# A change to a kernel

A Trainium2 kernel in raw Bass. Each change is traced through the code before it is run; then its result is given, and at the end why.

## The inputs

From the reference program:

~~~python
D_MODEL = 1024
BATCH = 1
SEQ = 256
DEPTH = 1
CONV_WIDTH = 512
CONV_KERNEL = 3
N_HEADS = 8
HEAD_DIM = 64
ATTN_WIDTH = N_HEADS * HEAD_DIM
MOBA_BLOCK = 256
MOBA_TOPK = 3
QUERY_CHUNK = 32
N_GROUPS = 4
EXPERTS_PER_GROUP = 8
N_EXPERTS = N_GROUPS * EXPERTS_PER_GROUP
EXPERT_TOPK = 2
D_EXPERT = 256
LN_EPS = 1e-5
IN_COLS = 3 * CONV_WIDTH + 3 * ATTN_WIDTH + 2 * D_MODEL
SPLITS = [CONV_WIDTH, 2 * CONV_WIDTH, 3 * CONV_WIDTH,
          3 * CONV_WIDTH + ATTN_WIDTH, 3 * CONV_WIDTH + 2 * ATTN_WIDTH,
          3 * CONV_WIDTH + 3 * ATTN_WIDTH, 3 * CONV_WIDTH + 3 * ATTN_WIDTH + D_MODEL]
kernel_name = 'hybrid_conv_moba_hmoe'
_drawn_inputs = setup_inputs
def setup_inputs(seed: int = 0) -> dict:
    key = jax.random.key(seed)
    ks = jax.random.split(key, 16)
    beta = (8.0 * DEPTH) ** -0.25
    nrm = lambda k, shape, sc: jax.random.normal(k, shape, jnp.float32) * sc
    ones = lambda n: jnp.ones((n,), jnp.float32)
    col_scale = jnp.concatenate([
        ones(CONV_WIDTH), ones(CONV_WIDTH), beta * ones(CONV_WIDTH),
        ones(ATTN_WIDTH), ones(ATTN_WIDTH), beta * ones(ATTN_WIDTH), ones(2 * D_MODEL)])
    return {
        'x': nrm(ks[0], (BATCH, SEQ, D_MODEL), 1.0),
        'w_in': nrm(ks[1], (DEPTH, D_MODEL, IN_COLS), D_MODEL ** -0.5) * col_scale,
        'conv_w': nrm(ks[2], (DEPTH, CONV_KERNEL, CONV_WIDTH), CONV_KERNEL ** -0.5),
        'w_out_conv': nrm(ks[3], (DEPTH, CONV_WIDTH, D_MODEL), beta * CONV_WIDTH ** -0.5),
        'w_out_attn': nrm(ks[4], (DEPTH, ATTN_WIDTH, D_MODEL), beta * ATTN_WIDTH ** -0.5),
        'w_o': nrm(ks[5], (DEPTH, D_MODEL, D_MODEL), beta * D_MODEL ** -0.5),
        'ln1_g': 1.0 + nrm(ks[6], (DEPTH, D_MODEL), 0.02),
        'ln1_b': nrm(ks[7], (DEPTH, D_MODEL), 0.02),
        'w_router_group': nrm(ks[8], (DEPTH, D_MODEL, N_GROUPS), D_MODEL ** -0.5),
        'w_router_expert': nrm(ks[9], (DEPTH, D_MODEL, N_EXPERTS), D_MODEL ** -0.5),
        'w_gate': nrm(ks[10], (DEPTH, N_EXPERTS, D_MODEL, D_EXPERT), beta * D_MODEL ** -0.5),
        'w_up': nrm(ks[11], (DEPTH, N_EXPERTS, D_MODEL, D_EXPERT), beta * D_MODEL ** -0.5),
        'w_down': nrm(ks[12], (DEPTH, N_EXPERTS, D_EXPERT, D_MODEL), beta * D_EXPERT ** -0.5),
        'ln2_g': 1.0 + nrm(ks[13], (DEPTH, D_MODEL), 0.02),
        'ln2_b': nrm(ks[14], (DEPTH, D_MODEL), 0.02),
    }
def setup_inputs(seed=0):
    import zlib
    import numpy as np
    out = dict(_drawn_inputs(seed))
    spreads = {}
    factors = {'ln1_b': 2.755, 'ln2_g': 7.51, 'ln2_b': 7.873, 'ln1_g': 2.675}
    for name, (base, spread) in spreads.items():
        noise = np.random.default_rng([zlib.crc32(name.encode()), seed]).standard_normal(out[name].shape)
        drawn = base * np.exp(spread * noise) if base else spread * noise
        out[name] = __import__('jax').numpy.asarray(drawn.astype(out[name].dtype))
    for name, factor in factors.items():
        out[name] = (out[name] * factor).astype(out[name].dtype)
    return out
~~~

## The kernel

This version passes the check below. Parts that the changes do not touch are left out, as marked.

~~~python
import numpy as np
import concourse.bass as bass
from concourse import mybir
from contextlib import ExitStack
F32 = mybir.dt.float32
F32R = mybir.dt.float32r
BF16 = mybir.dt.bfloat16
I32 = mybir.dt.int32
ALU = mybir.AluOpType
ACT = mybir.ActivationFunctionType
AX = mybir.AxisListType
P = 128
SEQ, DM = 256, 1024
TT = SEQ // P
KC = DM // P
CW, AW = 512, 512
CC = CW // P
NH, HD = 8, 64
NG, EPG, DE = 4, 8, 256
NE = NG * EPG
FC = DE // P
QE = 4
NQ = NE // QE
SLOTS = P // QE
NL = NG + NE
EPS = 1e-5
ALPHA = 2.0 ** 0.25
SCALE = HD ** -0.5
MASKED = -1e30
MAX_ROUNDS = NQ + TT * SEQ // SLOTS
N_CONSTS = 11
N_SMALL = 16 * 7
FAR = 1000000
COL_B, COL_C, COL_X, COL_Q, COL_K, COL_V = (CW * i for i in range(6))
COL_GA = 3 * CW + 3 * AW
COL_GB = COL_GA + DM
GRP = 2 * P
NRAW, NSPL = 2, 4
HALF = 512
X1_PARTS = TT
Y_PIECES = ((4, 0, HALF), (5, HALF, HALF + HALF // 2), (6, HALF + HALF // 2, DM))
NY = len(Y_PIECES)
WARM_X, WARM_UNIT, WARM_NORM = 4, 4, 4
WARM_ROUND = 4, 3
WARM_LAST = 2, 4, 6
WARM_ROUTE = 9
KHALF = KC // 2
KPARTS = ((0, 2), (2, KHALF), (KHALF, KC))
XG_BANK = 4, 7, 5
GATE_PARTS = KPARTS
NK = len(KPARTS)
def hybrid_block(nc, x, w_in, conv_w, w_out_conv, w_out_attn, w_o, ln1_g, ln1_b,
                 w_router_group, w_router_expert, w_gate, w_up, w_down, ln2_g, ln2_b, out):
    x_v = x[0, :, :].rearrange("(t p) d -> p t d", p=P)
    out_v = out[0, :, :].rearrange("(t p) d -> p t d", p=P)
    win_v = w_in[0, :, :].rearrange("(p k) c -> p k c", k=KC)
# ... lines 57 to 68 left out
    with ctx:
        def sb(name, shape, dt=F32, where=ctx):
            return where.enter_context(nc.sbuf_tensor(name, shape, dt))
        def sem(name):
            return ctx.enter_context(nc.semaphore(name))
# ... lines 74 to 90 left out
        gcol = sb("gcol", [P, KC])
        bcol = sb("bcol", [P, KC])
# ... lines 93 to 161 left out
        xg = sb("xg", [P, KC, P], where=xg_scope)
        xg_scope.close()
        h_scope = ExitStack()
        hs = sb("hs", [P, DE], where=h_scope)
        sb("h_gap", [P, DM - DE - FC * P], where=h_scope)
        hT = sb("hT", [P, FC, P], where=h_scope)
        h_scope.close()
        ys = sb("ys", [P, DM])
        comb_scope = ExitStack()
        hot = sb("hot", [P, TT, 2, NE], where=comb_scope)
        part = sb("part", [P, TT, NE], where=comb_scope)
        share = sb("share", [P, 2, TT, NG + 1], where=comb_scope)
        comb_scope.close()
        sg_scope = ExitStack()
        sg = sb("sg", [P, DE], where=sg_scope)
        sg_scope.close()
# ... lines 178 to 184 left out
        x1p = sb("x1p", [P, TT, KC, P])
# ... lines 186 to 197 left out
        rt = sb("rt", [P, 4, TT, NL], where=rt_scope)
        top = sb("top", [P, TT, 8], where=rt_scope)
        top_id = sb("top_id", [P, TT, 8], mybir.dt.uint32, rt_scope)
        passed = sb("passed", [P, MAX_ROUNDS + 1, NQ], where=rt_scope)
        chosen = sb("chosen", [P, TT, NE], BF16, rt_scope)
# ... lines 203 to 205 left out
        before = sb("before", [P, P], BF16, route_scope)
        ones_b = sb("ones_b", [P, P], BF16, route_scope)
        zeros_b = sb("zeros_b", [P, P], BF16, route_scope)
        expert_id = sb("expert_id", [P, NE], mybir.dt.uint32, route_scope)
# ... lines 210 to 213 left out
        both = sb("both", [P, NL], where=route_scope)
        route_scope.close()
        rt_scope.close()
        offs_scope.close()
        dn_r = sb("dn_r", [P, FC, DM])
        bank = [ctx.enter_context(nc.psum_tensor(f"bank{i}", [P, HALF], F32)) for i in range(8)]
        gu = [gu0, gu1]
        raw = [raw0, raw1]
        yt = [yt0, yt1]
        dn_early = [dn_z, dn_o, dn_x, dn_r]
        NE_EARLY = len(dn_early)
        result = gu0[:, 0, 0, :, :].rearrange("p k c -> p (k c)").rearrange("p (t d) -> p t d", t=TT)
        spare = gu0[:, 0, 1, :, :].rearrange("p k c -> p (k c)")
# ... lines 227 to 290 left out
        parts_ps = sem("parts_ps")
        lT_done = sem("lT_done")
        logit_ps = sem("logit_ps")
        gexp_in = sem("gexp_in")
        gexp_done = sem("gexp_done")
        routed = sem("routed")
        offs_read = sem("offs_read")
        rank_ps = sem("rank_ps")
        rank_read = sem("rank_read")
        rounds_done = sem("rounds_done")
        quads_done = sem("quads_done")
        y_link = sem("y_link")
        rstd2_done = sem("rstd2_done")
# ... lines 304 to 312 left out
        xg_ps = sem("xg_ps")
        xg_a = sem("xg_a")
        xg_v = sem("xg_v")
# ... lines 316 to 328 left out
        NA = len(phase_a)
        PB = NA + len(lead)
        JP = KC // 2
        START = {"q": COL_Q, "k": COL_K, "v": COL_V, "cc": COL_C, "cx": COL_X, "cb": COL_B,
# ... lines 333 to 336 left out
        UNITS = 2 * len(sequence)
        U0 = 2 * PB
        UPJ = 8
        APART_AT = P // 2
        AHEAD = NSPL - 2
        UA = 12
        LAST_PROBS = UA + 3 * CC
        assert UPJ % NSPL == 0 and UNITS == U0 + UPJ * (JP - 1) + 2
        def unit(n):
            return sequence[n // 2][0], 2 * sequence[n // 2][1] + n % 2
        def evacuated(n):
            mine = ("q", "k", "v", "cc")
            on_act = unit(n)[0] in mine
            return on_act, sum((unit(m)[0] in mine) == on_act for m in range(n + 1))
        block = ctx.enter_context(nc.Block())
        @block.sync
        def _(sp):
            def load_pair(slot, kind, idx, first=False):
                s = raw_in[slot]
                dst = raw[slot][:, :].rearrange("p (k c) -> p k c", k=KC)
# ... lines 357 to 369 left out
            def load_gu(h, q, experts=range(QE), parts=range(2)):
                for c in parts:
                    for e in experts:
                        sp.dma_start(gu[h][:, e, c, :, :],
                                     (wg_v, wu_v)[c][:, bass.ds(q * QE + e, 1), :, :]).then_inc(gu_in[h], 16)
            def load_dn_early(i, rows=slice(0, FC)):
                sp.dma_start(dn_early[i][:, rows, :], wd_v[:, QE + i, rows, :]).then_inc(dn_early_in, 16)
            def load_dn_one(q, e):
                sp.dma_start(dn[:, bass.ds(e, 1), :, :],
                             wd_v[:, bass.ds(q * QE + e, 1), :, :]).then_inc(dn_in[q % 2], 16)
            def load_dn(q):
                for e in range(QE):
                    load_dn_one(q, e)
            def load_dn_cols(i, q):
                _, lo, hi = Y_PIECES[i]
                if i == 0:
                    for j in range(FC):
                        sp.dma_start(dn[:, :, j, lo:hi],
                                     wd_v[:, q * QE:(q + 1) * QE, j, lo:hi]).then_inc(dn_left_in[j], 16)
                    sp.dma_start(dn[:, :, 0, hi:DM],
                                 wd_v[:, q * QE:(q + 1) * QE, 0, hi:DM]).then_inc(dn_first_rows_in, 16)
                else:
                    sp.dma_start(dn[:, :, 1, lo:hi],
                                 wd_v[:, q * QE:(q + 1) * QE, 1, lo:hi]).then_inc(dn_cols_in[i], 16)
            def load_last_gu(c):
                for e in range(QE):
                    for i in range(2 if c and e == QE - 1 else 1):
                        ks = slice(i * KHALF, (i + 1) * KHALF) if c and e == QE - 1 else slice(0, KC)
                        sp.dma_start(gu[(NQ - 1) % 2][:, e, c, ks, :],
                                     (wg_v, wu_v)[c][:, (NQ - 1) * QE + e, ks, :]
                                     ).then_inc(last_up_end if i else last_gu_in[c][e], 16)
            for t in range(TT):
                sp.dma_start(x1[:, t, :], x_v[:, t, :]).then_inc(x_in[t], 16)
# ... lines 403 to 444 left out
            sp.wait_ge(x1p_done, TT)
            load_gu(1, 1, [0], parts=[0])
            def through(q):
                return sp.value_load(bounds[0:1, bass.ds(q, 1)], min_val=1, max_val=MAX_ROUNDS)
            sp.wait_ge(rounds_done, 1)
            over = through(1)
            sp.wait_ge(quads_done, 1)
            load_dn_early(3, slice(1, FC))
            for i, (lo, hi) in enumerate(GATE_PARTS):
                ks = slice(lo, hi)
                sp.wait_ge(gate_ps[i], over)
                sp.dma_start(gu0[:, :, 0, ks, :], wg_v[:, 2 * QE:3 * QE, ks, :]).then_inc(gate2_in, 16)
            sp.wait_ge(gu_ps, over)
            load_gu(0, 2, parts=[1])
            sp.wait_ge(y_ps, NY * over)
            load_dn(2)
            sp.wait_ge(gu_ps, through(2))
            load_gu(1, 3, parts=[0])
            sp.wait_ge(y_ps, NY * through(2))
# ... lines 464 to 487 left out
        def _(pool):
            linked = [0]
            def link(ins):
                linked[0] += 1
                ins.then_inc(pool_link, 1)
                pool.wait_ge(pool_link, linked[0])
            def const(ins):
                ins.then_inc(consts, 1)
            link(pool.memset(ident[:, :], 0.0))
            pool.affine_select(out=ident[:, :], in_=ident[:, :], compare_op=ALU.not_equal, fill=1.0,
# ... lines 498 to 552 left out
        def _(act):
            def high(n, j=None):
                pair, s, more = n // 2, n % NSPL, 0 if j is None else j
                if n % 2 == 0:
                    act.wait_ge(raw_in[pair % NRAW], more * 16 * UPJ // NRAW
                                + 32 * (pair // NRAW + (pair % NRAW > 0)))
                if n >= NSPL:
                    by_pair = n % 2 == 0 and unit(n - NSPL)[0] == "v"
                    act.wait_ge(unit_done, more * UPJ + n - NSPL + 1 + by_pair)
                act.activation(wh[:, s, :].rearrange("p (k c) -> p k c", k=KC),
                               raw[pair % NRAW][:, :].rearrange("p (k c) -> p k c", k=KC)
                               [:, :, n % 2 * P:(n % 2 + 1) * P], ACT.Copy).then_inc(hi_done, 1)
# ... lines 565 to 586 left out
            def x_high(b):
                t, g = b // 2, b % 2
                act.wait_ge(xT_ps, b + 1)
                act.activation(xh[:, g * KHALF:(g + 1) * KHALF, t * P:(t + 1) * P],
                               bank[b][:, :].rearrange("p (k s) -> p k s", k=KHALF),
                               ACT.Copy).then_inc(xh_done, 1)
            def gates(done, halves=range(2)):
                for m in halves:
                    act.wait_ge(unit_done, done + m + 1)
                    act.activation(sig[:, m, :], bank[4 + m][:, :], ACT.Sigmoid).then_inc(sig_done, 1)
            for b in range(2 * TT):
                x_high(b)
            for n in range(2):
                for h in range(2):
                    act.wait_ge(first_in[h], 16)
                    ks = slice(h * KC // 2, (h + 1) * KC // 2)
                    ins = act.activation(wh[:, n, :].rearrange("p (k c) -> p k c", k=KC)[:, ks, :],
                                         raw0[:, :].rearrange("p (k c) -> p k c", k=KC)
                                         [:, ks, n * P:(n + 1) * P], ACT.Copy)
                    ins.then_inc(hi_done if h else first_hi, 1)
            for n in range(U0):
                kind, c = unit(n)
# ... lines 609 to 616 left out
                if kind == "q":
                    act.activation(qT[:, c, :], src, ACT.Copy, scale=SCALE).then_inc(evac_a, 1)
                elif kind == "k":
                    act.activation(kT[:, c, :], src, ACT.Copy).then_inc(evac_a, 1)
# ... lines 621 to 638 left out
            def y_high(j, m):
                act.wait_ge(y_done, 2 * j + m + 1)
                act.wait_ge(unit_done, UPJ * j + U0 + m - 1)
                act.activation(yh[:, m, :], yt[m][:, :], ACT.Copy).then_inc(yh_done, 1)
# ... lines 643 to 662 left out
            act.wait_ge(neg_mean_done, 1)
            for t in range(TT):
                act.wait_ge(z_sb[t], 2)
                act.activation(x1p[:, t, :, :], zx[:, t, :].rearrange("q (p k) -> q k p", k=KC), ACT.Identity,
                               scale=rstd[:, t:t + 1], bias=neg_mean[:, t:t + 1]).then_inc(x1p_done, 1)
            def take_gathered(n):
                for i in range(NK - 1):
                    act.wait_ge(xg_ps, NK * n - (NK - 1) + i)
                    lo = KPARTS[i][0]
                    for k in range(*KPARTS[i]):
                        act.activation(xg[:, k, :], bank[XG_BANK[i]][:, (k - lo) * P:(k - lo + 1) * P], ACT.Identity,
                                       scale=gcol[:, k:k + 1], bias=bcol[:, k:k + 1]).then_inc(xg_a, 1)
            def compute(n):
                act.wait_ge(gate_ps[-1], n)
                act.activation(sg[:, :], bank[6][:, 0:DE], ACT.Sigmoid).then_inc(sg_done, 1)
                act.wait_ge(hT_ps, n)
                act.activation(hT[:, :, :], bank[4][:, 0:SEQ].rearrange("p (j s) -> p j s", j=FC),
                               ACT.Copy).then_inc(hT_done, 1)
                act.wait_ge(put_ps, n)
                act.wait_ge(bank_free[6], n + 1)
                act.activation(put[:, :], bank[7][:, SEQ:2 * SEQ], ACT.Copy).then_inc(put_done, 1)
                for i in (0, 2):
                    b, lo, hi = Y_PIECES[i]
                    act.wait_ge(y_ps, NY * n - (NY - 1) + i)
                    act.activation(ys[:, lo:hi], bank[b][:, 0:hi - lo], ACT.Copy).then_inc(y_taken[i], 1)
            act.wait_ge(gexp_in, 1)
            act.activation(e_out, e_in, ACT.Exp).then_inc(gexp_done, 1)
# ... lines 690 to 697 left out
            for t in range(TT):
                act.wait_ge(rstd2_done, t + 1)
                act.activation(by_rstd[:, t, :], ident[:, :], ACT.Copy, scale=rstd[:, t:t + 1]).then_inc(diag_done, 1)
                if t == 0:
                    act.wait_ge(diag_done, 1)
                    act.activation(by_mean[:, 0, :], by_rstd[:, 0, :], ACT.Copy,
                                   scale=moments[:, 0, 0:1]).then_inc(diag_done, 1)
            for t, b in enumerate((4, 7)):
                act.wait_ge(normed_ps[t], 1)
# ... lines 707 to 710 left out
        def _(dve):
            linked = [0]
            def link(ins):
                linked[0] += 1
                ins.then_inc(dve_link, 1)
                dve.wait_ge(dve_link, linked[0])
            def low(n, j=None):
                pair, s, more = n // 2, n % NSPL, 0 if j is None else j
                dve.wait_ge(hi_done, more * UPJ + n + 1)
                dve.tensor_tensor(wl[:, s, :].rearrange("p (k c) -> p k c", k=KC),
                                  raw[pair % NRAW][:, :].rearrange("p (k c) -> p k c", k=KC)
                                  [:, :, n % 2 * P:(n % 2 + 1) * P],
                                  wh[:, s, :].bitcast(F32).rearrange("p (k c) -> p k c", k=KC),
                                  ALU.subtract).then_inc(lo_done, 1)
            def attention(i):
                c = i // 3
                if i % 3 == 0 and c < CC:
                    for j in range(2):
# ... lines 729 to 731 left out
                        dve.scalar_tensor_tensor(
                            sc[:, j, :, :], dist[:, :, :], float(2.0 ** (-8.0 * (2 * c + j + 1) / NH)),
                            bank[j][:, 0:3 * P].rearrange("p (b k) -> p b k", b=3),
                            ALU.mult, ALU.add).then_inc(score_sb, 1)
                    for j in range(2):
                        dve.wait_ge(score_sb, 2 * c + j + 1)
# ... lines 738 to 753 left out
            def x_low(b):
                t, g = b // 2, b % 2
                ks, cols = slice(g * KHALF, (g + 1) * KHALF), slice(t * P, (t + 1) * P)
                dve.wait_ge(xh_done, b + 1)
                dve.tensor_tensor(xl[:, ks, cols], bank[b][:, :].rearrange("p (k s) -> p k s", k=KHALF),
                                  xh[:, ks, cols].bitcast(F32), ALU.subtract).then_inc(xl_done, 1)
# ... lines 760 to 773 left out
            def scale_router():
                dve.wait_ge(consts, N_CONSTS)
                dve.wait_ge(small_in, N_SMALL)
                dve.tensor_tensor(both[:, :], ident[:, 0:NL], ident[:, APART_AT:APART_AT + NL], ALU.add)
                for v, cols in ((wrg, slice(0, NG)), (wre, slice(NG, NL))):
                    for w, o in ((gcol, 0), (bcol, NL)):
                        ins = dve.tensor_tensor(wr[:, :, o + cols.start:o + cols.stop], v[:, :, :],
                                                w[:, :].unsqueeze(2).to_broadcast([P, KC, cols.stop - cols.start]),
                                                ALU.mult)
                link(ins)
                dve.tensor_reduce(rsum_b[:, :], wr[:, :, :].rearrange("p k c -> p c k"), AX.X,
                                  ALU.add).then_inc(wrb_done, 1)
# ... lines 786 to 818 left out
            def y_chunk(j, m, done):
                dve.wait_ge(unit_done, done + m + 1)
                dve.wait_ge(sig_done, 2 * j + m + 1)
                dve.tensor_tensor(sig[:, m, :], sig[:, m, :], bank[6 + m][:, :],
                                  ALU.mult).then_inc(y_link, 1)
                dve.wait_ge(y_link, 2 * j + m + 1)
                dve.tensor_tensor(yt[m][:, :], sig[:, m, 0:SEQ], sig[:, m, SEQ:2 * SEQ],
                                  ALU.add).then_inc(y_done, 1)
            def y_low(j, m):
                dve.wait_ge(yh_done, 2 * j + m + 1)
                dve.tensor_tensor(yl[:, m, :], yt[m][:, :], yh[:, m, :].bitcast(F32),
                                  ALU.subtract).then_inc(yl_done, 1)
            for m in range(2):
                y_chunk(0, m, U0 - 2)
            def add_x(t, h):
                dve.wait_ge(unit_done, U0 + UPJ)
                dve.scalar_tensor_tensor(bank[2 * t + h][:, :], x1[:, t, h * HALF:(h + 1) * HALF], ALPHA,
                                         bank[2 * t + h][:, :], ALU.mult, ALU.add).then_inc(seeded, 1)
            for j in range(JP - 1):
                for i in range(UPJ):
# ... lines 839 to 847 left out
            def variance(t):
                link(dve.bn_aggr(moments[:, t, :], stats[:, t, :, :]))
                dve.tensor_scalar(moments[:, t, 1:2], moments[:, t, 1:2], EPS, None,
                                  ALU.add).then_inc(moment_done, 1)
            dve.wait_ge(bias_ps, 1)
            dve.tensor_copy(rsum_b[:, :], bank[4][:, 0:2 * NL]).then_inc(bias_read, 1)
# ... lines 854 to 862 left out
            def take_parts(t):
                dve.wait_ge(parts_ps, t + 1)
                dve.tensor_copy(lT[:, t, :], bank[4 + t][:, 0:P]).then_inc(lT_done, 1)
# ... lines 866 to 873 left out
            def over(v, n):
                return v.unsqueeze(2).to_broadcast([P, TT, n])
            def first_max(v, key, n, top, eq, hot, scratch, op=ALU.is_equal):
                link(dve.tensor_reduce(top, v, AX.X, ALU.max))
                for t in range(TT):
                    ins = dve.scalar_tensor_tensor(eq[:, t, :], v[:, t, :], top[:, t:t + 1], key,
                                                   ALU.is_ge, ALU.mult)
                link(ins)
                link(dve.tensor_reduce(scratch, eq, AX.X, ALU.max))
                link(dve.tensor_tensor(hot, eq, over(scratch, n), op))
            logit = rt[:, 0, :, :]
            gl, el = logit[:, :, 0:NG], logit[:, :, NG:NL]
            masked = rt[:, 1, :, 0:NE]
            hot1, hot2, top1, top2 = hot[:, :, 0, :], hot[:, :, 1, :], top[:, :, 0], top[:, :, 1]
            geq, gother = (rt[:, i, :, 0:NG] for i in (2, 3))
            gtop, tmp, gsum, w1, w2 = (rs[:, i, :] for i in range(5))
            dve.wait_ge(logit_ps, 1)
            for t in range(TT):
                ins = dve.scalar_tensor_tensor(logit[:, t, :], bank[4][:, t * NL:(t + 1) * NL],
                                               rstd[:, t:t + 1], offs[:, t, :], ALU.mult, ALU.add
                                               ).then_inc(offs_read, 1)
            dve.wait_ge(offs_read, TT)
            first_max(gl, group_key[:, :], NG, gtop, geq, gother, tmp, ALU.not_equal)
            for t in range(TT):
                ins = dve.scalar_tensor_tensor(masked[:, t, :].rearrange("p (g e) -> p g e", g=NG),
                                               gother[:, t, :].unsqueeze(2).to_broadcast([P, NG, EPG]), MASKED,
                                               el[:, t, :].rearrange("p (g e) -> p g e", g=NG),
                                               ALU.mult, ALU.add)
            link(ins)
            for t in range(TT):
                ins = dve.max(top[:, t, :], masked[:, t, :])
            link(ins)
            for t in range(TT):
                ins = dve.max_index(top_id[:, t, :], top[:, t, :], masked[:, t, :])
            link(ins)
            link(dve.tensor_tensor(hot[:, :, :, :], expert_id[:, :].unsqueeze(1).unsqueeze(1).to_broadcast(
                [P, TT, 2, NE]), top_id[:, :, 0:2].unsqueeze(3).to_broadcast([P, TT, 2, NE]), ALU.is_equal))
            dve.tensor_tensor(chosen[:, :, :], hot1, hot2, ALU.add).then_inc(routed, 1)
            dve.tensor_tensor(e_in[:, :, 0:NG], gl, over(gtop, NG), ALU.subtract)
            dve.tensor_tensor(e_in[:, :, NG], top2, top1, ALU.subtract).then_inc(gexp_in, 1)
            dve.wait_ge(rank_ps, 1)
            ranks = bank[5][:, 0:TT * NE].rearrange("p (t n) -> p t n", t=TT)
            link(dve.scalar_tensor_tensor(rank[:, :, :], ranks, float(FAR), chosen[:, :, :], ALU.add, ALU.mult))
            counts = bank[5][0:1, TT * NE:(TT + 1) * NE].rearrange("p (q e) -> p q e", q=NQ)
            rf, ri = rounds_f[0:1, :, :], rounds_i[0:1, 0, 0:NQ]
            def pick_slots(quad):
                for t in range(TT):
                    dve.tensor_tensor(pick[:, t, :, :],
                                      slot_id[:, :].unsqueeze(1).to_broadcast([P, QE, SLOTS]),
                                      rank[:, t, bass.ds(quad * QE, QE)].unsqueeze(2).to_broadcast(
                                          [P, QE, SLOTS]), ALU.is_equal).then_inc(pick_done, 1)
            pick_slots(0)
            link(dve.tensor_reduce(rf[:, 0, NQ:2 * NQ], counts, AX.X, ALU.max))
            dve.engine_nop().then_inc(rank_read, 1)
            link(dve.tensor_scalar(ri, rf[:, 0, NQ:2 * NQ], float(SLOTS - 1), None, ALU.add))
            link(dve.tensor_scalar(ri, ri, SLOTS.bit_length() - 1, None, ALU.logical_shift_right))
# ... lines 930 to 936 left out
            n_c = MAX_ROUNDS + 1
            link(dve.tensor_tensor(passed[0:1, :, :], round_id[0:1, :].unsqueeze(2).to_broadcast([1, n_c, NQ]),
                                   rf[:, 3, NQ:2 * NQ].unsqueeze(1).to_broadcast([1, n_c, NQ]), ALU.is_ge))
            link(dve.tensor_reduce(quad_f[0:1, :], passed[0:1, :, :], AX.X, ALU.add))
            dve.tensor_scalar(quad_of[0:1, :], quad_f[0:1, :], float(NQ - 1), None, ALU.min).then_inc(quads_done, 1)
            def take_gathered(n):
                dve.wait_ge(xg_ps, NK * n)
                for k in range(KC // 2, KC):
                    dve.tensor_scalar(xg[:, k, :], bank[5][:, k % 4 * P:(k % 4 + 1) * P],
                                      gcol[:, k:k + 1], bcol[:, k:k + 1], ALU.mult, ALU.add).then_inc(xg_v, 1)
            dve.wait_ge(gexp_done, 1)
            link(dve.tensor_reduce(gsum, e_out[:, :, 0:NG], AX.X, ALU.add))
            link(dve.scalar_tensor_tensor(w1, e_out[:, :, NG], 1.0, gsum, ALU.add, ALU.mult))
            link(dve.reciprocal(w1, w1))
            link(dve.tensor_tensor(w2, w1, e_out[:, :, NG], ALU.mult))
            dve.tensor_tensor(comb[:, :, :], hot1, over(w1, NE), ALU.mult)
            link(dve.tensor_tensor(part[:, :, :], hot2, over(w2, NE), ALU.mult))
            link(dve.tensor_tensor(comb[:, :, :], comb[:, :, :], part[:, :, :], ALU.add))
            def weigh_slots(n, quad):
                dve.wait_ge(pick_done, 2 * n)
                for t in range(TT):
                    dve.tensor_tensor(pick[:, t, :, :], pick[:, t, :, :],
                                      comb[:, t, bass.ds(quad * QE, QE)].unsqueeze(2).to_broadcast(
                                          [P, QE, SLOTS]), ALU.mult).then_inc(pickw_done, 1)
                dve.tensor_scalar(rank[:, :, bass.ds(quad * QE, QE)], rank[:, :, bass.ds(quad * QE, QE)],
                                  float(-SLOTS), None, ALU.add).then_inc(round_link, 1)
            def compute(c, coming):
                dve.wait_ge(sg_done, c + 1)
                dve.tensor_tensor(sg[:, :], sg[:, :], bank[6][:, 0:DE],
                                  ALU.mult).then_inc(round_link, 1)
                dve.wait_ge(round_link, 2 * c + 2)
                dve.wait_ge(gu_ps, c + 1)
                dve.tensor_tensor(hs[:, :], sg[:, :], bank[5][:, 0:DE],
                                  ALU.mult).then_inc(bank_free[6], 1)
                dve.wait_ge(put_ps, c + 1)
                pick_slots(coming)
            def take_y(c):
                b, lo, hi = Y_PIECES[1]
                dve.wait_ge(y_ps, NY * c + 2)
                dve.tensor_copy(ys[:, lo:hi], bank[b][:, 0:hi - lo]).then_inc(y_taken[1], 1)
            take_gathered(1)
            weigh_slots(1, 0)
            dve.wait_ge(rounds_done, 1)
            dve.wait_ge(quads_done, 1)
            last = dve.value_load(bounds[0:1, NQ + 1:NQ + 2], min_val=NQ - 1, max_val=MAX_ROUNDS)
            with dve.Fori(0, last) as c:
# ... lines 983 to 990 left out
            dve.tensor_scalar(less_scaled, lng[:, 0:HALF], -1.0, None, ALU.mult)
            dve.wait_ge(added, first + 1)
            dve.bn_stats(stats[:, 0, 0, :], bank[0][:, :])
            take_y(last)
            dve.wait_ge(added, first + TT)
            dve.bn_stats(stats[:, 1, 0, :], bank[2][:, :])
            dve.tensor_tensor(scaled, bank[0][:, :], lng[:, 0:HALF], ALU.mult).then_inc(scaled_done, 1)
            for t in range(TT):
                dve.wait_ge(added, first + TT + (NY - 1) * (t + 1))
                link(dve.bn_stats(stats[:, t, 1, :], bank[2 * t + 1][:, :]))
                variance(t)
            def centre(dst, t, h):
                cols = slice(h * HALF, (h + 1) * HALF)
                return dve.scalar_tensor_tensor(dst, bank[2 * t + h][:, :], moments[:, t, 0:1], lng[:, cols],
                                                ALU.subtract, ALU.mult)
            def finish(t, h):
                cols = slice(h * HALF, (h + 1) * HALF)
                dve.scalar_tensor_tensor(result[:, t, cols], result[:, t, cols], rstd[:, t:t + 1], lnb[:, cols],
                                         ALU.mult, ALU.add).then_inc(result_done[t][h], 1)
            dve.wait_ge(moment_done, 2 * TT)
            link(centre(result[:, 0, HALF:DM], 0, 1))
# ... lines 1012 to 1017 left out
        def _(pe):
            def low_words(n):
                s = n % NSPL
                return (wh[:, s, :].rearrange("p (k c) -> p k c", k=KC),
                        wl[:, s, :].rearrange("p (k c) -> p k c", k=KC))
            def product(dst, n, ks, high_in, low_in):
                h, l = low_words(n)
                for i, k in enumerate(ks):
                    for w, v in ((h, high_in), (h, low_in), (l, high_in)):
                        mm = pe.matmul(dst, w[:, k, :], v[:, i, :], start=(i == 0 and w is h and v is high_in),
                                       stop=(i == len(ks) - 1 and w is l))
                return mm
# ... lines 1030 to 1046 left out
            def late_low_product(dst, n):
                h, l = low_words(n)
                pe.wait_ge(hi_done, n + 1)
                for k in range(KC):
                    for v in (xh, xl):
                        pe.matmul(dst, h[:, k, :], v[:, k, :], start=(k == 0 and v is xh), stop=False)
                pe.wait_ge(lo_done, n + 1)
                for k in range(KC):
                    mm = pe.matmul(dst, l[:, k, :], xh[:, k, :], start=False, stop=(k == KC - 1))
                return mm
            def zero_sums():
                for b in range(2 * TT):
                    mm = pe.matmul(bank[b][:, :], zeros_b[:, :],
                                   zeros_b[:, :].unsqueeze(1).to_broadcast([P, HALF // P, P]),
                                   start=True, stop=True, skip_group_check=True)
                return mm
            def add_residual():
                for t in range(TT):
                    for h in range(2):
                        pe.matmul(bank[2 * t + h][:, :], ident[:, :], x1n[:, t, h * HALF:(h + 1) * HALF],
                                  start=False, stop=True, skip_group_check=True).then_inc(added, 1)
            def branches(n, j, m):
                pe.wait_ge(lo_done, UPJ * j + n + 1)
                if m == 0:
                    pe.wait_ge(ol_done, CC)
                    pe.wait_ge(zl_done, CC)
                product(bank[6 + m][:, 0:SEQ], n, range(CC), zh, zl)
                product(bank[6 + m][:, SEQ:2 * SEQ], n, range(CC, KC), oh, ol).then_inc(unit_done, 1)
# ... lines 1075 to 1110 left out
            def stay_warm(n, b=7):
                for _ in range(n):
                    pe.matmul(bank[b][:, 0:P], ident[:, :], ident[:, :], start=True, stop=True)
# ... lines 1114 to 1197 left out
            def transpose_tile(t):
                pe.wait_ge(z_sb[t], 2)
                for k in range(KC):
                    mm = pe.transpose(bank[4 + 2 * t + k // 4][:, (k % 4) * P:(k % 4 + 1) * P],
                                      zx[:, t, k::KC], ident[:, :])
                    if k % 4 == 3:
                        mm.then_inc(x1T_ps, 1)
            def logit_parts(t):
                for k in range(KC):
                    if t and k % KHALF == 0:
                        pe.wait_ge(bank_free[6 + k // KHALF], 1)
                    at = APART_AT * (k % 2)
                    mm = pe.matmul(bank[4 + t][at:at + NL, 0:P], wr[:, k, 0:NL], x1T[:, k, t * P:(t + 1) * P],
                                   start=(k < 2), stop=(k >= KC - 2), skip_group_check=True)
                mm.then_inc(parts_ps, 1)
            def logits(t):
                pe.wait_ge(lT_done, t + 1)
                return pe.matmul(bank[4][:, t * NL:(t + 1) * NL], lT[:, t, :], both[:, :],
                                 start=True, stop=True, skip_group_check=True)
# ... lines 1217 to 1223 left out
            logits(0)
            logits(1).then_inc(logit_ps, 1)
            pe.wait_ge(moment_done, TT)
            zero_sums()
            stay_warm(WARM_ROUTE)
            pe.wait_ge(routed, 1)
            first, second = chosen[:, 0, :], chosen[:, 1, :]
            pe.matmul(bank[5][:, 0:NE], before[:, :], first, start=True, stop=True)
            pe.matmul(bank[5][:, NE:2 * NE], ones_b[:, :], first, start=True, stop=False)
            pe.matmul(bank[5][:, NE:2 * NE], before[:, :], second, start=False, stop=True)
            pe.matmul(bank[5][:, TT * NE:(TT + 1) * NE], ones_b[:, :], first, start=True, stop=False)
            pe.matmul(bank[5][:, TT * NE:(TT + 1) * NE], ones_b[:, :], second,
                      start=False, stop=True).then_inc(rank_ps, 1)
            def gather(c, parts):
                for i in parts:
                    lo, hi = KPARTS[i]
                    for k in range(lo, hi):
                        for t in range(TT):
                            if k == 0:
                                pe.wait_ge(pick_done, 2 * c + t + 1)
                            mm = pe.matmul(bank[XG_BANK[i]][:, (k - lo) * P:(k - lo + 1) * P], x1p[:, t, k, :],
                                           pick[:, t, :, :].rearrange("p e s -> p (e s)"),
                                           start=(t == 0), stop=(t == TT - 1))
                    mm.then_inc(xg_ps, 1)
            pe.wait_ge(x1p_done, TT)
            def dn_loaded(q):
                if q == 1:
                    pe.wait_ge(dn_early_in, 16 * (NE_EARLY + 1))
                else:
                    pe.wait_ge(dn_in[q % 2], 16 * QE * ((q - q % 2) // 2 + 1 - q % 2))
            def dn_of(q, e):
                if (q, e) == (3, 0):
                    return dn_r
                return dn_early[e] if q == 1 else dn[:, e, :, :]
            def quad(q, first, half, loads, last_quad):
                    w = gu[half]
                    end = pe.alloc_register(f"end{q}")
                    with pe.Fori(first, end) as c:
                        gather(c, range(NK - 1 if q == 0 else NK))
                        pe.wait_ge(bank_free[6], c + 1)
                        if not last_quad:
                            pe.wait_ge(gu_in[half], 16 * QE * (2 * loads - (half == 0 and loads > 1)))
                        if q == 2:
                            pe.wait_ge(gate2_in, 16 * len(GATE_PARTS))
                        for part in range(2):
                            if last_quad:
                                for e in range(QE):
                                    pe.wait_ge(last_gu_in[part][e], 16)
                                    if part and e < QE - 1:
                                        stay_warm(WARM_LAST[e])
                            for k in range(KC):
                                if last_quad and part == 1 and k == KHALF:
                                    pe.wait_ge(last_up_end, 16)
                                if q == 0 and part == 0 and k == KHALF:
                                    pe.wait_ge(rank_read, 1)
                                    gather(c, [NK - 1])
                                if part == 0 and k < KC // 2:
                                    pe.wait_ge(xg_a, KC // 2 * c + k + 1)
                                elif part == 0:
                                    pe.wait_ge(xg_v, KC // 2 * c + k - KC // 2 + 1)
                                for e in range(QE):
                                    g = slice(SLOTS * e, SLOTS * (e + 1))
# ... lines 1286 to 1308 left out
                        pe.wait_ge(hT_done, c + 1)
                        def down(i, rows=range(FC)):
                            b, lo, hi = Y_PIECES[i]
                            if last_quad and i == 0:
                                pe.wait_ge(dn_left_in[rows[0]], 16)
                            elif last_quad:
                                pe.wait_ge(dn_cols_in[i] if FC - 1 in rows else dn_first_rows_in, 16)
                            elif i == 0:
                                dn_loaded(q)
# ... lines 1318 to 1322 left out
                            if FC - 1 in rows:
                                mm.then_inc(y_ps, 1)
                        def scatter(i, tiles=range(TT)):
                            _, lo, hi = Y_PIECES[i]
                            pe.wait_ge(y_taken[i], c + 1)
                            if i == 0:
                                pe.wait_ge(put_done, c + 1)
                            for t in tiles:
                                pe.matmul(bank[2 * t + lo // HALF][:, lo % HALF:lo % HALF + hi - lo],
                                          put[:, t * P:(t + 1) * P], ys[:, lo:hi], start=False, stop=True,
                                          skip_group_check=True).then_inc(added, 1)
# ... lines 1334 to 1369 left out
_INS = ['x', 'w_in', 'conv_w', 'w_out_conv', 'w_out_attn', 'w_o', 'ln1_g', 'ln1_b',
        'w_router_group', 'w_router_expert', 'w_gate', 'w_up', 'w_down', 'ln2_g', 'ln2_b']
def kernel(**inputs):
# ... lines 1373 to 1378 left out
    for name in _INS:
        a = _np.ascontiguousarray(inputs[name])
        arrays[f"in_{name}"] = a
        args.append(nc.dram_tensor(f"in_{name}", a.shape, _mybir.dt.from_np(a.dtype),
                                   kind="ExternalInput").ap())
    args.append(nc.dram_tensor("out_0", (1, SEQ, DM), _mybir.dt.float32, kind="ExternalOutput").ap())
# ... lines 1385 to 1388 left out
~~~

## The check

Each version is built for the chip and then run in the instruction-level simulator with its race detector on. The run must end, and the outputs must be finite and agree with the reference within bounds. A version can fail by a data race, a semaphore race, a deadlock, NaN or inf, wrong values, a read of memory that it has not written, or a refusal by the build. The simulator fills memory that was never written with NaN and refuses most reads of bytes that still belong to an earlier tile.

## Change 1, to the kernel above

~~~diff
--- before.py
+++ after.py
@@ -45,9 +45,8 @@
 WARM_LAST = 2, 4, 6
 WARM_ROUTE = 9
 KHALF = KC // 2
-KPARTS = ((0, 2), (2, KHALF), (KHALF, KC))
-XG_BANK = 4, 7, 5
-GATE_PARTS = KPARTS
+KPARTS = ((0, 1), (1, 2), (2, 3), (3, 4), (4, 5), (5, KC))
+GATE_PARTS = ((0, 2), (2, KHALF), (KHALF, KC))
 NK = len(KPARTS)
 def hybrid_block(nc, x, w_in, conv_w, w_out_conv, w_out_attn, w_o, ln1_g, ln1_b,
                  w_router_group, w_router_expert, w_gate, w_up, w_down, ln2_g, ln2_b, out):
@@ -168,7 +167,7 @@
         h_scope.close()
         ys = sb("ys", [P, DM])
         comb_scope = ExitStack()
-        hot = sb("hot", [P, TT, 2, NE], where=comb_scope)
+        hot = sb("hot", [P, TT, 2, NE], BF16, comb_scope)
         part = sb("part", [P, TT, NE], where=comb_scope)
         share = sb("share", [P, 2, TT, NG + 1], where=comb_scope)
         comb_scope.close()
@@ -217,6 +216,9 @@
         offs_scope.close()
         dn_r = sb("dn_r", [P, FC, DM])
         bank = [ctx.enter_context(nc.psum_tensor(f"bank{i}", [P, HALF], F32)) for i in range(8)]
+        def gathered_at(k):
+            b, at = (4, k) if k < 2 else (7, k - 2) if k < KHALF else (5, k - KHALF)
+            return bank[b][:, at * P:(at + 1) * P]
         gu = [gu0, gu1]
         raw = [raw0, raw1]
         yt = [yt0, yt1]
@@ -294,6 +296,7 @@
         gexp_in = sem("gexp_in")
         gexp_done = sem("gexp_done")
         routed = sem("routed")
+        chosen_done = sem("chosen_done")
         offs_read = sem("offs_read")
         rank_ps = sem("rank_ps")
         rank_read = sem("rank_read")
@@ -448,12 +451,13 @@
                 return sp.value_load(bounds[0:1, bass.ds(q, 1)], min_val=1, max_val=MAX_ROUNDS)
             sp.wait_ge(rounds_done, 1)
             over = through(1)
-            sp.wait_ge(quads_done, 1)
-            load_dn_early(3, slice(1, FC))
             for i, (lo, hi) in enumerate(GATE_PARTS):
                 ks = slice(lo, hi)
                 sp.wait_ge(gate_ps[i], over)
                 sp.dma_start(gu0[:, :, 0, ks, :], wg_v[:, 2 * QE:3 * QE, ks, :]).then_inc(gate2_in, 16)
+                if i == 0:
+                    sp.wait_ge(quads_done, 1)
+                    load_dn_early(3, slice(1, FC))
             sp.wait_ge(gu_ps, over)
             load_gu(0, 2, parts=[1])
             sp.wait_ge(y_ps, NY * over)
@@ -666,12 +670,10 @@
                 act.activation(x1p[:, t, :, :], zx[:, t, :].rearrange("q (p k) -> q k p", k=KC), ACT.Identity,
                                scale=rstd[:, t:t + 1], bias=neg_mean[:, t:t + 1]).then_inc(x1p_done, 1)
             def take_gathered(n):
-                for i in range(NK - 1):
-                    act.wait_ge(xg_ps, NK * n - (NK - 1) + i)
-                    lo = KPARTS[i][0]
-                    for k in range(*KPARTS[i]):
-                        act.activation(xg[:, k, :], bank[XG_BANK[i]][:, (k - lo) * P:(k - lo + 1) * P], ACT.Identity,
-                                       scale=gcol[:, k:k + 1], bias=bcol[:, k:k + 1]).then_inc(xg_a, 1)
+                for k in range(KHALF):
+                    act.wait_ge(xg_ps, NK * n - (NK - 1) + k)
+                    act.activation(xg[:, k, :], gathered_at(k), ACT.Identity,
+                                   scale=gcol[:, k:k + 1], bias=bcol[:, k:k + 1]).then_inc(xg_a, 1)
             def compute(n):
                 act.wait_ge(gate_ps[-1], n)
                 act.activation(sg[:, :], bank[6][:, 0:DE], ACT.Sigmoid).then_inc(sg_done, 1)
@@ -885,7 +887,7 @@
             gl, el = logit[:, :, 0:NG], logit[:, :, NG:NL]
             masked = rt[:, 1, :, 0:NE]
             hot1, hot2, top1, top2 = hot[:, :, 0, :], hot[:, :, 1, :], top[:, :, 0], top[:, :, 1]
-            geq, gother = (rt[:, i, :, 0:NG] for i in (2, 3))
+            geq, gother = (rt[:, i, 0, 0:TT * NG].rearrange("p (t g) -> p t g", g=NG) for i in (2, 3))
             gtop, tmp, gsum, w1, w2 = (rs[:, i, :] for i in range(5))
             dve.wait_ge(logit_ps, 1)
             for t in range(TT):
@@ -894,23 +896,23 @@
                                                ).then_inc(offs_read, 1)
             dve.wait_ge(offs_read, TT)
             first_max(gl, group_key[:, :], NG, gtop, geq, gother, tmp, ALU.not_equal)
-            for t in range(TT):
-                ins = dve.scalar_tensor_tensor(masked[:, t, :].rearrange("p (g e) -> p g e", g=NG),
-                                               gother[:, t, :].unsqueeze(2).to_broadcast([P, NG, EPG]), MASKED,
-                                               el[:, t, :].rearrange("p (g e) -> p g e", g=NG),
-                                               ALU.mult, ALU.add)
-            link(ins)
+            link(dve.scalar_tensor_tensor(masked.rearrange("p t (g e) -> p t g e", g=NG),
+                                          gother.unsqueeze(3).to_broadcast([P, TT, NG, EPG]), MASKED,
+                                          el.rearrange("p t (g e) -> p t g e", g=NG), ALU.mult, ALU.add))
             for t in range(TT):
                 ins = dve.max(top[:, t, :], masked[:, t, :])
             link(ins)
             for t in range(TT):
                 ins = dve.max_index(top_id[:, t, :], top[:, t, :], masked[:, t, :])
             link(ins)
-            link(dve.tensor_tensor(hot[:, :, :, :], expert_id[:, :].unsqueeze(1).unsqueeze(1).to_broadcast(
-                [P, TT, 2, NE]), top_id[:, :, 0:2].unsqueeze(3).to_broadcast([P, TT, 2, NE]), ALU.is_equal))
-            dve.tensor_tensor(chosen[:, :, :], hot1, hot2, ALU.add).then_inc(routed, 1)
+            dve.tensor_tensor(hot[:, :, :, :], expert_id[:, :].unsqueeze(1).unsqueeze(1).to_broadcast(
+                [P, TT, 2, NE]), top_id[:, :, 0:2].unsqueeze(3).to_broadcast([P, TT, 2, NE]),
+                ALU.is_equal).then_inc(routed, 1)
+            dve.wait_ge(routed, 1)
+            dve.tensor_tensor(chosen[:, :, :], hot1, hot2, ALU.add).then_inc(chosen_done, 1)
             dve.tensor_tensor(e_in[:, :, 0:NG], gl, over(gtop, NG), ALU.subtract)
             dve.tensor_tensor(e_in[:, :, NG], top2, top1, ALU.subtract).then_inc(gexp_in, 1)
+            dve.wait_ge(chosen_done, 1)
             dve.wait_ge(rank_ps, 1)
             ranks = bank[5][:, 0:TT * NE].rearrange("p (t n) -> p t n", t=TT)
             link(dve.scalar_tensor_tensor(rank[:, :, :], ranks, float(FAR), chosen[:, :, :], ALU.add, ALU.mult))
@@ -940,9 +942,10 @@
             link(dve.tensor_reduce(quad_f[0:1, :], passed[0:1, :, :], AX.X, ALU.add))
             dve.tensor_scalar(quad_of[0:1, :], quad_f[0:1, :], float(NQ - 1), None, ALU.min).then_inc(quads_done, 1)
             def take_gathered(n):
-                dve.wait_ge(xg_ps, NK * n)
-                for k in range(KC // 2, KC):
-                    dve.tensor_scalar(xg[:, k, :], bank[5][:, k % 4 * P:(k % 4 + 1) * P],
+                for k in range(KHALF, KC):
+                    if k <= KHALF + 1:
+                        dve.wait_ge(xg_ps, NK * n - (k == KHALF))
+                    dve.tensor_scalar(xg[:, k, :], gathered_at(k),
                                       gcol[:, k:k + 1], bcol[:, k:k + 1], ALU.mult, ALU.add).then_inc(xg_v, 1)
             dve.wait_ge(gexp_done, 1)
             link(dve.tensor_reduce(gsum, e_out[:, :, 0:NG], AX.X, ALU.add))
@@ -1227,13 +1230,12 @@
             zero_sums()
             stay_warm(WARM_ROUTE)
             pe.wait_ge(routed, 1)
-            first, second = chosen[:, 0, :], chosen[:, 1, :]
-            pe.matmul(bank[5][:, 0:NE], before[:, :], first, start=True, stop=True)
-            pe.matmul(bank[5][:, NE:2 * NE], ones_b[:, :], first, start=True, stop=False)
-            pe.matmul(bank[5][:, NE:2 * NE], before[:, :], second, start=False, stop=True)
-            pe.matmul(bank[5][:, TT * NE:(TT + 1) * NE], ones_b[:, :], first, start=True, stop=False)
-            pe.matmul(bank[5][:, TT * NE:(TT + 1) * NE], ones_b[:, :], second,
-                      start=False, stop=True).then_inc(rank_ps, 1)
+            for n, tiles in enumerate(([(before, 0)], [(ones_b, 0), (before, 1)], [(ones_b, 0), (ones_b, 1)])):
+                for w, t in tiles:
+                    for i in range(2):
+                        mm = pe.matmul(bank[5][:, n * NE:(n + 1) * NE], w[:, :], hot[:, t, i, :],
+                                       start=((w, t) == tiles[0] and i == 0), stop=((w, t) == tiles[-1] and i == 1))
+            mm.then_inc(rank_ps, 1)
             def gather(c, parts):
                 for i in parts:
                     lo, hi = KPARTS[i]
@@ -1241,7 +1243,7 @@
                         for t in range(TT):
                             if k == 0:
                                 pe.wait_ge(pick_done, 2 * c + t + 1)
-                            mm = pe.matmul(bank[XG_BANK[i]][:, (k - lo) * P:(k - lo + 1) * P], x1p[:, t, k, :],
+                            mm = pe.matmul(gathered_at(k), x1p[:, t, k, :],
                                            pick[:, t, :, :].rearrange("p e s -> p (e s)"),
                                            start=(t == 0), stop=(t == TT - 1))
                     mm.then_inc(xg_ps, 1)
@@ -1259,7 +1261,7 @@
                     w = gu[half]
                     end = pe.alloc_register(f"end{q}")
                     with pe.Fori(first, end) as c:
-                        gather(c, range(NK - 1 if q == 0 else NK))
+                        gather(c, range(2 if q == 0 else NK))
                         pe.wait_ge(bank_free[6], c + 1)
                         if not last_quad:
                             pe.wait_ge(gu_in[half], 16 * QE * (2 * loads - (half == 0 and loads > 1)))
@@ -1274,9 +1276,11 @@
                             for k in range(KC):
                                 if last_quad and part == 1 and k == KHALF:
                                     pe.wait_ge(last_up_end, 16)
+                                if q == 0 and part == 0 and k == 2:
+                                    pe.wait_ge(rank_read, 1)
+                                    gather(c, range(2, 5))
                                 if q == 0 and part == 0 and k == KHALF:
-                                    pe.wait_ge(rank_read, 1)
-                                    gather(c, [NK - 1])
+                                    gather(c, range(5, NK))
                                 if part == 0 and k < KC // 2:
                                     pe.wait_ge(xg_a, KC // 2 * c + k + 1)
                                 elif part == 0:
~~~

### Trace

1. The hunks, in order.
- `KPARTS` becomes six parts (k=0, 1, 2, 3, 4, then 5..7), so `NK` is 6. `XG_BANK` goes. `GATE_PARTS` keeps the three old parts.
- `hot` becomes BF16, so `part` and `share` shift down in `comb_scope`.
- `gathered_at(k)` puts k=0,1 in bank 4, k=2,3 in bank 7 and k=4..7 in bank 5.
- There is a new semaphore `chosen_done`.
- SP: the `quads_done` wait and `load_dn_early(3, ...)` move behind the first gate load.
- ACT `take_gathered` waits once per k.
- DVE: `geq`/`gother` become packed views. `masked` is written by one instruction. `routed` moves to `hot`, and `chosen` increments `chosen_done`.
- DVE `take_gathered` waits at k=4 and k=5.
- PE: the rank matmuls read `hot`. `gather` writes `gathered_at(k)`. In quad 0 the gather is split 0..1, 2..4 and 5.

2. Sizes and aliases of `hot`. It has 2*2*32 elements, 512 bytes before and 256 now. `part` takes 256 bytes and `share` 80, so the scope shrinks. `sg` is opened after `comb_scope` closes and may cover the same bytes. ACT writes `sg` after `gate_ps[-1]`. That needs all gate products, hence `xg_v`, which DVE increments in `take_gathered(1)`, placed after the last `comb` addition from `hot` and `part`. The rank matmuls reading `hot` precede the gate matmuls on PE. The order therefore holds.

3. Routing on DVE. `geq = rt[:, 2, 0, 0:8]` viewed as (2,4) fits inside NL=36, and `gother` lies in plane 3; `logit` and `masked` are planes 0 and 1, so nothing overlaps. The single `masked` operation has shapes [P,2,4,8]: `gother` has steps 4, 1, 0, while `el` and `masked` have a tile step of 36. It is linked before `dve.max`. The operands are all in SBUF and start on one quadrant.

4. `hot` to `chosen`. The `hot` comparison increments `routed`; `dve.wait_ge(routed, 1)` precedes `chosen = hot1 + hot2`. `chosen` is read by the `rank` operation, after `dve.wait_ge(chosen_done, 1)`. Each semaphore has one increment, so no wait can be met by a different one. BF16 holds 0 and 1 exactly.

5. Rank matmuls. PE waits `routed >= 1`, then for n=0 multiplies `before` with `hot[:,0,0]` and `hot[:,0,1]`: start on the first, stop on the second. For n=1 there are four matmuls, `ones_b` on tile 0 then `before` on tile 1; for n=2 four with `ones_b`. `(w, t) == tiles[0]` compares handles first; the two entries of n=2 differ in t even though w is the same. Each group ends before the next starts, so clearing the bank's bits harms nothing. Both operands are BF16. The sums equal those over `chosen`. `rank_ps` gets one increment.

6. Semaphore values of the gather. Each round gives six `xg_ps` increments. Round n=1: ACT waits 6-5+k = 1, 2, 3, 4; DVE waits 5 for k=4 and 6 for k=5. Round 2: ACT 7..10, DVE 11, 12. A later round n gives 6n-5 to 6n-2, then 6n-1 and 6n. In each case the value names exactly the part that holds that k. `pick_done` is still waited at k=0, which part 0 always issues first.

7. Can quad 0 deadlock? PE issues parts 0 and 1, then the gate products for k=0,1, which need `xg_a` 1 and 2; ACT can supply them from `xg_ps` 1 and 2. At k=2 PE waits `rank_read`, which DVE increments before its `take_gathered`. Parts 2..4 follow, the products for k=2,3, then part 5, then `xg_v`. Nothing waits in a cycle. The bytes of `ranks` and `counts` in bank 5 are read before `rank_read`, and bank 5 is first written by part 4 after that wait.

8. SP. `quads_done` is now waited after `gate_ps[0] >= over`. DVE issues `quads_done` before any round, so this wait opens. `load_dn_early(3, slice(1, FC))` stays ahead of the rest of the queue and still waits for `quads_done`, which covers its bytes shared with `passed`. Quad 1 waits `16 * (NE_EARLY + 1)`. Closed. The gate lines themselves are left out, so how `gate_ps[i]` is incremented cannot be read here.

9. Which bank does ACT read while PE writes? Before the change, a part was a bank: bank 4 held part 0 and its increment came after both k=0 and k=1 were written; PE went on to bank 7. Now `mm.then_inc(xg_ps, 1)` fires after k=0 alone. ACT passes `act.wait_ge(xg_ps, 1)` and reads `gathered_at(0)`, bank 4 columns 0:128, all partitions. PE, without any wait (the `pick_done` wait is only for k==0), issues k=1 into bank 4 columns 128:256, two matmuls with start on the first. Does anything order the two? The only waits of PE after part 0 in quad 0 are `bank_free[6]` and `xg_a`, both after part 1. The ACT wait for k=0 asks only for 1. So nothing orders them.

10. What that means on the chip. The Trainium skill's PSUM page says that a TensorE write and a ScalarE read of one bank and quadrant at once raise `PSUM_COLLISION`, also for disjoint columns, and that reads then return wrong data. It says to guard by bank and quadrant rather than by address. Both accesses span all 128 partitions, so all quadrants meet.

11. The same pattern elsewhere. Bank 7: ACT reads k=2 after `xg_ps` 3 while PE writes k=3. Bank 5: DVE reads k=4 after `xg_ps` 5 while PE writes k=5..7. In quad 0 the products for k=2,3 stand between them, but these wait for `xg_a`, which says nothing about DVE's read. In quads 1 and later all six parts run back to back, so all three banks are exposed.

12. Could ACT be late enough to miss the overlap? On round 1 ACT may still be finishing `x1p` or the Exp, and then PE may be past k=1. On later rounds ACT waits at the top of `take_gathered`, and a 128-column matmul pair takes about the time the semaphore needs to travel. The lack of order exists on every schedule; whether the cycles overlap depends on timing.

13. Other values: the bits cleared by the start of k=1 do not alter the data of k=0, which is finished. If bank sharing were tolerated, the numbers would agree.

14. Weighing. Routing, counts, aliases and waits hold. The one fault is unordered access by two engines to a single PSUM bank, first in bank 4 at k=0 against k=1, and then in banks 7 and 5. The old layout, with parts 0 and 1 in different banks although four blocks fit one bank, kept these apart. The forecast is a reported race on a PSUM bank; the chance of a pass rests on the checker judging by address alone.

Verdict before the run: it fails with a data race (chance of passing: 36 in 100).

### Result

The version failed with a data race.

~~~text
PsumBankConflict: PSUM bank conflict (core 0): Activation READ(bank4) and the earlier PE WRITE(bank4) both use PSUM bank 4, partitions 0-31, and nothing orders them: the earlier instruction is PE instruction #1390 and engine Activation is only synchronized with PE instructions through #1388.
Prior Instruction I-3043 :  PE Matmult out=[dt.float32@bank4_set+128:[[512, 128], [1, 128]]] in=[dt.float32@pick_set+128:[[256, 128], [1, 128]], dt.float32@x1p_set+1152:[[2048, 128], [1, 128]]] start_tensor_calc=False stop_tensor_calc=True tile_size=(128, 128) tile_position=(0, 0)  update:S[xg_ps]++1
Current Instruction I-766 : ACT Activation wait:S[xg_ps]>=1 out=[dt.float32@xg_set:[[1024, 128], [1, 128]]] in=[dt.float32@bank4_set:[[512, 128], [1, 128]], dt.float32@bcol_set:[[8, 128], [1, 1]], dt.float32@gcol_set:[[8, 128], [1, 1]], 0] func=ActivationFunctionType.Identity  update:S[xg_a]++1
~~~

## Trying a fix

Step 9 found this fault, and step 11 its repeats in banks 7 and 5: the ACT read of bank4 with `xg_ps>=1` knows PE through #1388, while PE #1390 closes k=1 in the same bank. Each reader must wait for its bank's last part.

~~~diff
--- before.py
+++ after.py
@@ -672,5 +672,5 @@
             def take_gathered(n):
                 for k in range(KHALF):
-                    act.wait_ge(xg_ps, NK * n - (NK - 1) + k)
+                    act.wait_ge(xg_ps, NK * n - (NK - 1) + (k | 1))
                     act.activation(xg[:, k, :], gathered_at(k), ACT.Identity,
                                    scale=gcol[:, k:k + 1], bias=bcol[:, k:k + 1]).then_inc(xg_a, 1)
@@ -943,7 +943,6 @@
             dve.tensor_scalar(quad_of[0:1, :], quad_f[0:1, :], float(NQ - 1), None, ALU.min).then_inc(quads_done, 1)
             def take_gathered(n):
+                dve.wait_ge(xg_ps, NK * n)
                 for k in range(KHALF, KC):
-                    if k <= KHALF + 1:
-                        dve.wait_ge(xg_ps, NK * n - (k == KHALF))
                     dve.tensor_scalar(xg[:, k, :], gathered_at(k),
                                       gcol[:, k:k + 1], bcol[:, k:k + 1], ALU.mult, ALU.add).then_inc(xg_v, 1)
~~~

ACT now waits for 6n-4 at k=0,1 and 6n-2 at k=2,3; DVE waits for 6n. Each value names the last gather write of the bank read. In quad 0 PE issues parts 0..1, 2..4 and 5 before the `xg_a` or `xg_v` wait that needs them, so no cycle forms. Nothing is allocated. The remaining risk is a later fault hidden by this one, such as the moved `load_dn_early` or the left-out gate lines. Chance of passing: 88 in 100.

The patched version passed the check.

The run confirms the order by bank: the patched version passed in the simulator's check, though it was not run on a chip. The patch cures the fault, because each reader waits for the last gather write of its bank. It gives up the earlier starts at k=0, k=2 and k=4; the split of the gather in quad 0 and the routing changes stay. The waits for banks 7 and 5 were not tested alone.

## Why change 1 failed

The rule that decides the case is on the Trainium skill's PSUM page: guard PSUM by bank and quadrant, not by address. In the original kernel each part had a bank to itself and its increment followed the part's last matmul, so the engine that read a bank had waited for all its gather writes.

A chip would be harmed if the accesses overlap: the page reports `PSUM_COLLISION` and wrong data for such pairs even on disjoint columns.

The trace in hindsight. The trace's forecast was right. Step 9 decided it.

One sentence there is false: "The only waits of PE after part 0 in quad 0 are `bank_free[6]` and `xg_a`". The code also waits for `gu_in[half]`, `rank_read` and `hT_done`, among others; these come after part 1, so the finding stands.

Step 12 guesses at timing ("takes about the time the semaphore needs to travel") and at ACT's round loop, which is left out. Its remark that ACT may still be finishing `x1p` on round 1 while PE is past k=1 is false: PE runs `pe.wait_ge(x1p_done, TT)` before its first gather. Step 13's agreeing numbers were not run.

The result settles step 14's doubt: the checker judges by bank, since the columns are disjoint. Step 11's hazards in banks 7 and 5 follow from the same lines, but no run reported them; the patched version orders both. The try's doubt about the moved `load_dn_early` and the left-out gate lines did not come true: no second fault showed.

To carry over. When a completion increment is split so that a reader starts earlier, check that no later matmul of the producer that the reader has not waited for writes the PSUM bank and quadrant being read, whatever its columns, unless the producer waits for the reader first.
